# A change to a kernel

A Trainium2 kernel in raw Bass. Each change is traced through the code before it is run; then its result is given, and at the end why.

## The inputs

From the reference program:

~~~python
D_MODEL = 1024
BATCH = 1
SEQ = 512
DEPTH = 1
HEAD_DIM = 64
N_HEADS_A = 8
N_KV_A = 2
N_HEADS_B = 8
N_KV_B = 2
WIDTH_A = N_HEADS_A * HEAD_DIM
WIDTH_B = N_HEADS_B * HEAD_DIM
MIX_WIDTH = WIDTH_A + WIDTH_B
Q_BLOCK = 128
WINDOW = 128
GRID_W = 64
ROPE_THETA = 10000.0
EPS = 1e-6
D_FF = ((8 * D_MODEL + 3 * 256 - 1) // (3 * 256)) * 256
IN_COLS = (N_HEADS_A + 2 * N_KV_A + N_HEADS_B + 2 * N_KV_B) * HEAD_DIM
SPLITS = tuple(int(s) for s in np.cumsum([WIDTH_A, N_KV_A * HEAD_DIM, N_KV_A * HEAD_DIM,
                                           WIDTH_B, N_KV_B * HEAD_DIM])[:])
CHUNK = 64
MIX_WIDTH_2 = D_MODEL
ATTN_WIDTH = MIX_WIDTH_2 // 2
N_HEADS = 8
HEAD_DIM_2 = ATTN_WIDTH // N_HEADS
POOL_WIDTH = MIX_WIDTH_2 - ATTN_WIDTH
POOL_WINDOWS = (2, 4, 8, 16)
N_POOL_GROUPS = len(POOL_WINDOWS)
POOL_GROUP = POOL_WIDTH // N_POOL_GROUPS
IN_WIDTH = 3 * ATTN_WIDTH + N_HEADS + POOL_WIDTH
D_FF_2 = -(-(8 * D_MODEL) // (3 * 256)) * 256
def setup_inputs(seed=0):
    out = dict(first_inputs(seed))
    for name, value in second_inputs(seed + 1).items():
        if name != "x":
            out[name + "_2"] = value
    return out
def setup_inputs(seed=0):
    import zlib
    import numpy as np
    out = dict(_drawn_inputs(seed))
    spreads = {}
    factors = {'sink_b': 8.0}
    for name, (base, spread) in spreads.items():
        noise = np.random.default_rng([zlib.crc32(name.encode()), seed]).standard_normal(out[name].shape)
        drawn = base * np.exp(spread * noise) if base else spread * noise
        out[name] = __import__('jax').numpy.asarray(drawn.astype(out[name].dtype))
    for name, factor in factors.items():
        out[name] = (out[name] * factor).astype(out[name].dtype)
    return out
~~~

## The kernel

This version passes the check below. Parts that the changes do not touch are left out, as marked.

~~~python
import concourse.bass as bass
from concourse import mybir
from contextlib import ExitStack
F32 = mybir.dt.float32
F32R = mybir.dt.float32r
ALU = mybir.AluOpType
ACT = mybir.ActivationFunctionType
AX = mybir.AxisListType
D, S, NT, KD = 1024, 512, 4, 8
HD = 64
FC = 22
EPS = 1e-6
# ... lines 13 to 15 left out
O_RAW, RAW_N, RAW_B = 27648, 3, 4160
# ... lines 17 to 24 left out
class Queue:
    def __init__(self):
        self.items, self.seen, self.sem = [], {}, None
    def wait(self, *after):
        for t in after:
# ... lines 30 to 35 left out
            if self.seen.get(sem.name, 0) < n:
                self.seen[sem.name] = n
                self.items.append((None, sem.handle, n))
    def __call__(self, fn, *after):
        self.wait(*after)
        self.sem.n += 1
        self.items.append((fn, self.sem.handle, 1))
        return (self.sem, self.sem.n)
    def quiet(self, fn, *after):
        self.wait(*after)
        self.items.append((fn, None, 0))
    def dma(self, out, in_, sem, *after):
        self.wait(*after)
        sem.n += 16
        self.items.append((lambda e: e.dma_start(out, in_), sem.handle, 16))
        return (sem, sem.n)
    def last(self):
        return (self.sem, self.sem.n) if self.sem.n else None
    def run(self, eng):
        for fn, sem, n in self.items:
            if fn is None:
                eng.wait_ge(sem, n)
            elif sem is None:
                fn(eng)
            else:
                fn(eng).then_inc(sem, n)
class Slots:
    def __init__(self, slots):
        self.free = [(s, []) for s in slots]
    def take(self):
        return self.free.pop(0)
    def give(self, slot, *tokens):
        self.free.append((slot, list(tokens)))
def build_kernel(nc, a, out, stop=None, dump=None):
# ... lines 70 to 74 left out
    with ctx:
        sp, pe, dve, act, pool = Queue(), Queue(), Queue(), Queue(), Queue()
        queues = dict(pe=pe, dve=dve, act=act, pool=pool)
        def phase(name):
            for k, q in queues.items():
                q.sem = sem(f"{k}_{name}")
        marks = {}
        def now():
            return [q.last() for q in queues.values()]
        XN = at("XN", [128, NT, D], F32, O_XN)
        GR = at("GR", [128, 2, D], F32, O_GR)
        IDF = at("IDF", [128, 128], F32, O_ID)
        IDR = at("IDR", [128, 128], F32R, O_IDR)
        SMC = at("SMC", [128, C_N], F32, O_SM)
        WRK = at("WRK", [128, 512 - C_N], F32, O_SM + 4 * C_N)
        RAW = at("RAW", [128, RAW_N, RAW_B // 4], F32, O_RAW)
        SPL = at("SPL", [128, SPL_N, 2, SPL_B // 8], F32R, O_SPL)
        HT = at("HT", [128, KD, 2, S], F32R, O_H)
        def z(name, shape, dtype, off):
            n = 4
            for s in shape[1:]:
                n *= s
            assert off % 32 == 0 and off + n <= Z_B, (name, off, n, Z_B)
            return at(name, shape, dtype, O_Z + off)
        PS = ctx.enter_context(nc.psum_tensor("PS", [128, 8 * 512], F32))
        def bank(b, n=512, o=0):
            return PS[:, b * 512 + o:b * 512 + o + n]
        banks = Slots(range(8))
# ... lines 103 to 108 left out
        def f(x):
            return x.bitcast(F32)
        def mm(out_, lhsT, rhs, start, stop):
            return lambda e: e.matmul(out_, lhsT, rhs, start=start, stop=stop, skip_group_check=True)
        def mm3(out_, l, r, start, stop, after=(), signal=False):
            (lh, ll), (rh, rl) = l, r
            pe.quiet(mm(out_, lh, rh, start, False), *after)
            pe.quiet(mm(out_, lh, rl, False, False))
            last = mm(out_, ll, rh, False, stop)
            return pe(last) if signal else pe.quiet(last)
        def a_copy(o, i, *after, scale=None):
            if scale is None:
                return act(lambda e: e.activation(o, i, ACT.Copy), *after)
            return act(lambda e: e.activation(o, i, ACT.Copy, scale=scale), *after)
        def a_fn(o, i, func, *after, **kw):
            return act(lambda e: e.activation(o, i, func, **kw), *after)
        def tt(q, o, x, y, op, *after):
            return q(lambda e: e.tensor_tensor(o, x, y, op), *after)
# ... lines 127 to 134 left out
        def zero(q, o, *after):
            return q(lambda e: e.memset(o.bitcast(F32), 0.0), *after)
        o_sem = [sem(f"out{i}") for i in range(2 * NT)]
        def finish(loc=None):
            if loc is not None:
                for n, (name, ap) in enumerate(dump.items()):
                    sp.dma(out[name], ap(loc), o_sem[n], now())
            for s in o_sem:
                sp.wait((s, s.n))
# ... lines 144 to 153 left out
        units, turn_of = [], [0]
# ... lines 155 to 164 left out
        raw_sem = [sem(f"raw{i}") for i in range(RAW_N)]
        raw_free = [None] * RAW_N
        loaded, ready, wstate = {}, {}, dict(load=0, split=0)
        def w_load():
            i = wstate["load"]
            if i >= len(units):
                return
            wstate["load"] += 1
# ... lines 173 to 197 stand in the diff
            return (units[i][2].hi, units[i][2].lo), ready[i]
        def w_done(i, tok, pump=True):
            units[i][2].busy, units[i][2].free = False, tok
            if pump:
                w_split()
        Z_QB, Z_KA, Z_KB, Z_VA, Z_VB, Z_QA = 0, 16384, 24576, 32768, 43008, 53248
        Z_PT, Z_P, Z_MSK, Z_SQ = 69632, 94208, 102400, 103936
# ... lines 205 to 208 left out
        for slot in xo + xd:
            slot.busy = True
        U_IN = plan(a["w1a"], 512)
# ... lines 212 to 220 left out
        U_DN = plan_down(a["wd1"])
        U_FU = plan(a["wfu"], 1040)
        U_V = plan(a["wv"], 1024)
        U_QK = plan(a["wqk"], 1024)
        U_BAND = plan(a["band"], 1024)
        U_WP = plan(a["wpool"], 512)
        U_OUT2 = plan(a["wo2"], 1024)
        U_GU2 = plan(a["wgu2"], 1024)
        U_DN2 = plan_down(a["wd2"])
        def cut(pair, o, n):
            return pair[0][:, o:o + n], pair[1][:, o:o + n]
        def ht(k, o, n):
            return HT[:, k, 0, o:o + n], HT[:, k, 1, o:o + n]
# ... lines 234 to 236 left out
        c_sem = [sem(f"cst{i}") for i in range(6)]
# ... lines 238 to 240 left out
        def load_xt(n, ks):
# ... lines 242 to 250 stand in the diff
        w_load()
        load_xt(3, slice(4, 6))
        QA = z("QA", [128, 8, S], F32R, Z_QA)
        QB = z("QB", [128, 8, S], F32R, Z_QB)
        QBf = z("QBf", [128, 8, S], F32, Z_QB)
        KA = z("KA", [128, 2, 2, S], F32R, Z_KA)
        KB = z("KB", [128, 2, 2, S], F32R, Z_KB)
        VA = z("VA", [128, NT, 2, 320], F32R, Z_VA)
        VB = z("VB", [128, NT, 2, 320], F32R, Z_VB)
# ... lines 260 to 263 left out
        TMP = [z("TMP0", [128, 3, S], F32, 92160), z("TMP1", [128, 3, S], F32, Z_PT),
               z("TMP2", [128, 3, S], F32, Z_PT + 6144)]
        ST = [z("ST0", [128, 8, 128], F32R, 98304), z("ST1", [128, 8, 128], F32R, Z_PT + 12288)]
# ... lines 267 to 277 left out
        t_ht = []
# ... lines 279 to 287 left out
        t_x = [sp.dma(XN[:, i, :], a["x"][i * 128:(i + 1) * 128, :], x_sem[i]) for i in range(NT)]
        t_tab = sp.dma(TABA[:, :, :, :], a["tabA"], c_sem[1])
        t_idf = sp.dma(IDF[:, :], a["ident"], c_sem[2])
        t_tabb = sp.dma(TABB[:, :, :, :], a["tabB"], c_sem[3])
# ... lines 292 to 299 left out
        t_rx = rsqrt(rx, msx, 4, t_a)
# ... lines 301 to 303 left out
        for w, c in ((0, C_QG), (1, C_KG)):
# ... lines 305 to 307 left out
            t_tg.append(tt(pool, TG[:, 2 * w, :, :], TABA[:, 0, :, :], gb, ALU.mult, t_tab, t_smc))
# ... lines 309 to 330 stand in the diff
            after.extend(t_ht)
        heads = lambda x: x.rearrange("p (h d) -> p h d", d=HD)
# ... lines 333 to 362 left out
        def tile(i):
            return slice(i * 128, (i + 1) * 128)
# ... lines 365 to 372 stand in the diff
            assert [b for b, _ in b1] == list(range(b1[0][0], b1[0][0] + NT))
            (s, t_T), (s2, t_T2) = tmp.take(), tmp.take()
            T, KR = TMP[s], TMP[s2][:, 0:2, :].rearrange("p a (i n) -> p (a i) n", n=256)
# ... lines 376 to 389 left out
            def rope(x, t_x, tab, t_tab_, dst, cs):
                t1 = tt(pool, v2(per[1]), v2(x), cs[0].unsqueeze(2).to_broadcast([128, NT, 2, HD]), ALU.mult, t_x,
                        t_tab_)
                t2 = [tt(dve, v2(per[2])[:, :, :, o:o + 32], v2(x)[:, :, :, 32 - o:64 - o],
                         cs[1][:, :, o:o + 32].unsqueeze(2).to_broadcast([128, NT, 2, 32]), ALU.mult, t_x, t_tab_)
# ... lines 395 to 410 stand in the diff
                out_[i] = [th, tl]
            banks.give(b, tl)
        def kv_round(i):
            st, t_S = stage.take()
# ... lines 415 to 421 left out
        def kv_turn(i):
            st, t_s = kv_part[i]
            t, (t_ka[i], t_kb[i]) = turn_halves(ST[st], t_s, [KA[:, :, :, tile(i)].rearrange("p h s t -> p (h s) t"),
                                                              KB[:, :, :, tile(i)].rearrange("p h s t -> p (h s) t")],
                                                (act, act))
            stage.give(st, t)
        b2 = [banks.take() for _ in range(NT)]
# ... lines 429 to 440 stand in the diff
        qa_part = {}
# ... lines 442 to 461 left out
        def q_a_round(i):
            s, t12 = qa_part[i]
            st, t_S = stage.take()
            t_r = tt(dve, TMP[s][:, 0, :], TMP[s][:, 1, :], TMP[s][:, 2, :], ALU.add, t12)
            t = round_heads(heads(TMP[s][:, 0, :]), ST[st], t_r, t_S)
            tmp.give(s, t)
            qa_part[i] = (st, t)
        def q_a_turn(i):
            st, t_s = qa_part[i]
            t, t_qa[i] = turn_halves(ST[st], t_s, [QA[:, 0:4, tile(i)], QA[:, 4:8, tile(i)]], (act, dve))
            stage.give(st, t)
# ... lines 473 to 479 left out
        q_a_rope(0)
# ... lines 481 to 505 stand in the diff
            def span(kind, h):
                ks = [j for i in (2 * h, 2 * h + 1) for j in kind["keys"](i)]
# ... lines 508 to 548 left out
            def step_turn(u):
                kind, p, h, e, i = unit[u]
                d = st[u]
# ... lines 552 to 561 stand in the diff
                                                            IDF[:, :]))(c)
                    if c == len(ks) - 1:
                        t = pe(fn, d["p"], bfree, t_idf)
                    else:
# ... lines 566 to 585 stand in the diff
                if h == 0 and e == 0 and part == 0:
                    ot[0] = banks.take()
                ob, free = ot[0]
                for j in mine:
# ... lines 590 to 599 stand in the diff
# ... lines 600 to 613 left out
        def pairs(kind):
            return [(kind, p, h, e, i) for p in range(4) for h in (0, 1) for e in (0, 1) for i in (2 * h, 2 * h + 1)]
        def mt(k):
            return HT[:, k, 0, :], HT[:, k, 1, :]
        t_mt = [None] * 8
# ... lines 619 to 642 left out
        def qk_scores(Q, K, keys, t_q, t_k):
            def scores(p, e, i, o, free):
                ks = keys(i)
                kk = slice(ks[0] * 128, ks[-1] * 128 + 128)
                q = Q[:, 2 * p + e, tile(i)]
                pe.quiet(mm(o, q, K[:, p // 2, 0, kk], True, False), free, t_q[i], [t_k[j] for j in ks])
                return pe(mm(o, q, K[:, p // 2, 1, kk], False, True))
            return scores
# ... lines 651 to 673 left out
        def q_b_round(i):
            R = QBf[:, 4:8, tile(i)].rearrange("p c (h d) -> p c h d", d=HD)
            dst = lambda o: STB[:, :, o:o + HD].rearrange("p (c h) d -> p c h d", h=2)
            th = a_copy(dst(0), R, t_tb2[0], stb[0], t_ht_free)
            stb[0] = [th, tt(dve, dst(HD), R, f(dst(0)), ALU.subtract, th)]
# ... lines 679 to 694 stand in the diff
        va = lambda V: (lambda p, e, j: tuple(V[:, j, hl, 64 + 128 * (p // 2) - 64 * e:192 + 128 * (p // 2) - 64 * e]
# ... lines 696 to 704 stand in the diff
        ra, rb = work(4), work(4)
        t_r = {}
        def stats_a():
            t_r["a"] = group_rstd(ra, SQSA[:, :], sqa)
            for n in range(2):
                t_gr[n] = sp.dma(GR[:, n, :], a["gain"][n].to_broadcast([128, D]), g_sem[n], now())
            sqb["free"].append(pe.last())
            sqb["sq"] = sqa["sq"]
            for slot in xo:
                slot.busy, slot.free = False, pe.last()
# ... lines 715 to 749 stand in the diff
        HALF = (slice(0, 512), slice(512, 1024))
# ... lines 751 to 757 left out
        def add_normed(i, srcs, gain, t_gain, E, gap, *after):
            cols, sq, t_r_ = row_rstd(srcs, E[:, 1, :], *after)
            gap()
            read, t_xi = [], []
# ... lines 762 to 768 stand in the diff
        def normed(i, t_xi, gain, t_gain, E, gap, *after):
            cols, sq, t_r_ = row_rstd([(XN[:, i, HALF[c]], t_xi[c]) for c in range(2)], E[:, 1, :], *after)
            gap()
            t = [stt(E[:, 1, h], XN[:, i, h], cols[:, 2:3], gain[:, h], ALU.mult, ALU.mult, t_r_, sq, t_gain, *after)
                 for h in HALF]
            ecols.give(cols, t)
            return t
        t_h = [None] * NT
        hbuf = {}
        def turn_h(E, slots):
            def turn_(i):
# ... lines 780 to 786 left out
                t_h[i] = toks
# ... lines 788 to 815 stand in the diff
                    w_done(u, t)
                return t
            def post(fc, bg, bu, tg, tu):
# ... lines 819 to 828 left out
                gp.give(q, th, tl)
# ... lines 830 to 839 stand in the diff
            for fc in range(2, FC):
# ... lines 841 to 845 left out
        def down(u0, G, t_g):
            bs = [[banks.take() for _ in range(2)] for _ in range(NT)]
            toks = {}
            def products(i, c, u, k, first, last, signal):
                pair, t_w = w_get(u)
                b, free = bs[i][c]
                return mm3(bank(b), (G[:, k, 0, tile(i)], G[:, k, 1, tile(i)]), cut(pair, c * 512, 512), first, last,
                           after=[free if first else None, t_w, t_g[k]], signal=signal)
# ... lines 854 to 865 left out
            def m(i):
# ... lines 867 to 896 stand in the diff
            out_part(i, 1, half_b)
# ... lines 898 to 906 stand in the diff
        G = z("G", [128, FC, 2, S], F32R, 8192)
        SG = z("SG", [128, 2, S], F32, 0)
        GP = z("GP", [128, 2, S], F32, 4096)
        t_epi = now()
        t_g = ffn(U_GU, G, SG, GP, [t_attn, t_epi], t_epi, turn_o)
        for n in range(2):
            t_gr[n] = sp.dma(GR[:, n, :], a["gain"][2 + n].to_broadcast([128, D]), g_sem[n], t_epi)
# ... lines 914 to 934 stand in the diff
        t_down = now()
        Z_Q2, Z_K2, Z_V2, Z_X, Z_Y, Z_YH, Z_MK2, Z_R = 0, 16384, 32768, 57344, 59392, 61440, 65536, 67584
# ... lines 937 to 942 left out
        MSK2 = z("MSK2", [128, S], F32, Z_MK2)
        U = z("U", [128, 2, NT, S], F32R, Z_R + 16384)
# ... lines 945 to 947 left out
# ... lines 948 to 956 stand in the diff
                first, last = k == 0, k == KD - 1
                mm3(bank(b0, 264), ht(k, i * 128, 128), cut(pair, o, 264), first, last, after=[f0, t_w, t_h[i]])
                t = mm3(bank(b1_, 256), ht(k, i * 128, 128), cut(pair, o + 264, 256), first, last, after=[f1],
                        signal=last or (i == NT - 1 and k % 2 == 1))
# ... lines 961 to 971 left out
# ... lines 972 to 981 stand in the diff
        t_x0 = [zero(pool, x, t_down) for x in (X2[:, :], YH[:, :, :], V2[:, :, :, :, 64:128])]
# ... lines 983 to 994 left out
# ... lines 995 to 1002 stand in the diff
# ... lines 1003 to 1007 left out
        TL = z("TL", [128, 2, S], F32, 0)
        CH = z("CH", [128, S], F32R, Z_L + 3328)
# ... lines 1010 to 1014 left out
        hi, lo, w2 = CH[rows, :], TL[rows, 0, :], TL[rows, 1, :]
        th = a_copy(hi, crow, t, t_down)
        tl = tt(dve, lo, crow, f(hi), ALU.subtract, th, t_down)
        banks.give(cb, tl)
        t_xy = []
        for dst, c in ((X2, C_M), (Y2, C_M + 3)):
# ... lines 1021 to 1037 left out
            (t_k2 if isk else t_q2)[p] = [th, tl]
# ... lines 1039 to 1047 stand in the diff
            b, free = banks.take()
# ... lines 1049 to 1056 left out
            hi, lo = mt(g)
            th = a_copy(hi, bank(b), t, t_ht_free)
            tl = tt(dve, lo, bank(b), f(hi), ALU.subtract, th, t_ht_free)
# ... lines 1060 to 1067 stand in the diff
            t = mm3(bank(b), cut(pair, g * 128, 128), mt(g), True, True, after=[free, t_w, t_pl[g]], signal=True)
            col = SMC[:, C_PS + g:C_PS + g + 1]
            hi, lo = mt(4 + g)
            th = a_copy(hi, bank(b), t, t_ht_free, scale=col)
            tl = stt(lo, bank(b), col, f(hi), ALU.mult, ALU.subtract, th, t_ht_free)
            banks.give(b, tl)
# ... lines 1074 to 1080 stand in the diff
            for k in range(4):
                pair, t_w = w_get(U_OUT2 + k)
                m = mt(4 + k)
# ... lines 1084 to 1090 stand in the diff
        def pick(h, *after):
# ... lines 1092 to 1094 left out
        keys_c = lambda i: range(i + 1)
# ... lines 1096 to 1110 left out
        pick(0)
# ... lines 1112 to 1118 stand in the diff
        put(0, lambda: band(0))
        put(1, lambda: band(1))
        put(1, lambda: band(2))
        put(2, lambda: band(3))
# ... lines 1123 to 1130 stand in the diff
        phase("o2")
        E = z("E3", [128, 2, 2, D], F32, Z_R)
        e_slots = Slots([0, 1])
        bs = [[banks.take() for _ in range(2)] for _ in range(NT)]
        t_o2 = {}
        def m_o2(i, ks=range(4), by_unit=False):
# ... lines 1137 to 1146 left out
        def add_plain(i, t, bs_i):
            outs = []
            for c, h in enumerate(HALF):
# ... lines 1150 to 1180 stand in the diff
    f = lambda n: np.asarray(inputs[n], dtype=np.float32)
# ... lines 1182 to 1194 left out
    kv = kmajor(np.concatenate([ka_va, kb_vb], axis=1), 1)
    a["w1a"] = c(kv[0:2])
    kv = kv[2:].reshape(3, 2, 128, 512).transpose(0, 2, 1, 3).reshape(3, 128, 1024)
# ... lines 1198 to 1214 left out
        for first in (0, 1):
# ... lines 1216 to 1218 left out
    smc = np.zeros((128, C_N), np.float32)
# ... lines 1220 to 1247 left out
        both = np.stack([np.concatenate([co, co], axis=1), np.concatenate([-si, si], axis=1)])
# ... lines 1249 to 1252 left out
    before, after = np.where(j >= i, 0.0, NEG), np.where(j <= i, 0.0, NEG)
# ... lines 1254 to 1269 left out
~~~

## The check

Each version is built for the chip and then run in the instruction-level simulator with its race detector on. The run must end, and the outputs must be finite and agree with the reference within bounds. A version can fail by a data race, a semaphore race, a deadlock, NaN or inf, wrong values, a read of memory that it has not written, or a refusal by the build. The simulator fills memory that was never written with NaN and refuses most reads of bytes that still belong to an earlier tile.

## Change 1, to the kernel above

~~~diff
--- before.py
+++ after.py
@@ -173,25 +173,42 @@
             src, n, _ = units[i]
             r = i % RAW_N
             loaded[i] = sp.dma(RAW[:, r, 0:n], src, raw_sem[r], raw_free[r])
-        def w_split(on_pool=False):
+        def w_split():
             i = wstate["split"]
             if i >= len(units) or units[i][2].busy:
                 return False
+            assert not wstate.get("open")
             wstate["split"] += 1
             _, n, slot = units[i]
             slot.busy = True
             r = i % RAW_N
             raw, hi, lo = RAW[:, r, 0:n], slot.hi[:, 0:n], slot.lo[:, 0:n]
             th = a_copy(hi, raw, loaded[i], slot.free)
-            if on_pool:
-                tl = [tt(pool, lo[:, c], raw[:, c], f(hi)[:, c], ALU.subtract, loaded[i], th, slot.free)
-                      for c in (slice(0, n // 2), slice(n // 2, n))]
-            else:
-                tl = tt(dve, lo, raw, f(hi), ALU.subtract, loaded[i], th, slot.free)
+            tl = tt(dve, lo, raw, f(hi), ALU.subtract, loaded[i], th, slot.free)
             raw_free[r] = [th, tl]
             ready[i] = [th, tl]
             w_load()
             return True
+        def w_pieces(n_parts=4):
+            u = {}
+            def hi_():
+                i = wstate["split"]
+                assert i < len(units) and not units[i][2].busy and not wstate.get("open")
+                wstate["split"], wstate["open"] = i + 1, True
+                _, n, slot = units[i]
+                slot.busy = True
+                raw = RAW[:, i % RAW_N, 0:n]
+                u.update(i=i, n=n, slot=slot, raw=raw, t=[a_copy(slot.hi[:, 0:n], raw, loaded[i], slot.free)])
+            def lo_(p):
+                w = u["n"] // n_parts
+                c, slot = slice(p * w, (p + 1) * w), u["slot"]
+                u["t"].append(tt(pool, slot.lo[:, c], u["raw"][:, c], f(slot.hi[:, c]), ALU.subtract,
+                                 loaded[u["i"]], u["t"][0], slot.free))
+                if p == n_parts - 1:
+                    raw_free[u["i"] % RAW_N] = ready[u["i"]] = u["t"]
+                    wstate["open"] = False
+                    w_load()
+            return [hi_] + [lambda p=p: lo_(p) for p in range(n_parts)]
         def w_get(i):
             while wstate["split"] <= i:
                 assert w_split(), (i, wstate)
@@ -242,9 +259,9 @@
             t = sp.dma(XT[:, ks, :], a["xT"][:, ks, :], xt_sem[n])
             for k in range(ks.start, ks.stop):
                 t_xt[k] = t
+        t_smc = sp.dma(SMC[:, :], a["smc"], c_sem[0])
         load_xt(0, slice(0, 1))
         w_load()
-        t_smc = sp.dma(SMC[:, :], a["smc"], c_sem[0])
         load_xt(1, slice(1, 2))
         w_load()
         load_xt(2, slice(2, 4))
@@ -309,22 +326,30 @@
             t_tg.append(tt(pool, TG[:, 2 * w + 1, :, :].rearrange("p i (t d) -> p i t d", t=2),
                            TABA[:, 1, :, :].rearrange("p i (t d) -> p i t d", t=2), gs, ALU.mult, t_tab, t_smc))
         def project(u0, sizes, n, outs, b_free, toks):
-            def part(u, k0, m):
+            def chunk(u, k, o, end):
                 pair, t_w = w_get(u)
-                for k in range(k0, k0 + m):
-                    w = cut(pair, (k - k0) * n, n)
+                w, last = cut(pair, o * n, n), k == KD - 1
+                if k == 0:
+                    (th_h, tl_h), (th_w, tl_w) = t_ht[0], t_w
                     for i in range(NT):
-                        last = k == KD - 1
-                        t = mm3(outs[i], ht(k, i * 128, 128), w, k == 0, last,
-                                after=[t_ht[k], t_w, b_free[i] if k == 0 else None],
-                                signal=last or (i == NT - 1 and k == k0 + m - 1))
+                        pe.quiet(mm(outs[i], ht(0, i * 128, 128)[0], w[0], True, False), b_free[i], th_h, th_w)
+                    for i in range(NT):
+                        pe.quiet(mm(outs[i], ht(0, i * 128, 128)[0], w[1], False, False), tl_w)
+                    for i in range(NT):
+                        t = pe(mm(outs[i], ht(0, i * 128, 128)[1], w[0], False, False), tl_h)
+                else:
+                    for i in range(NT):
+                        t = mm3(outs[i], ht(k, i * 128, 128), w, False, last, after=[t_ht[k], t_w],
+                                signal=last or (i == NT - 1 and end))
                         if last:
                             toks[i] = t
-                w_done(u, t)
-            k0, parts = 0, []
-            for n_, m in enumerate(sizes):
-                parts.append(lambda u=u0 + n_, k0=k0, m=m: part(u, k0, m))
-                k0 += m
+                if end:
+                    w_done(u, t, pump=False)
+            k, parts = 0, []
+            for m, size in enumerate(sizes):
+                for o in range(size):
+                    parts.append(lambda u=u0 + m, k=k, o=o, end=o == size - 1: chunk(u, k, o, end))
+                    k += 1
             return parts
         tmp, stage = Slots([0, 1, 2]), Slots([0, 1])
         for _, after in tmp.free[1:] + stage.free[1:]:
@@ -365,8 +390,11 @@
         t_va, t_ka, t_vb, t_kb, t_qa, t_qb = ([None] * NT for _ in range(6))
         b1 = [banks.take() for _ in range(NT)]
         t_c1 = [None] * NT
-        for part in project(U_IN, (1, 1, 2, 2, 2), 512, [bank(b) for b, _ in b1], [fr for _, fr in b1], t_c1):
+        for k, part in enumerate(project(U_IN, (1, 1, 2, 2, 2), 512, [bank(b) for b, _ in b1],
+                                         [fr for _, fr in b1], t_c1)):
             part()
+            if k in (0, 1, 3, 5):
+                w_split()
         kv_part = {}
         def kv_norm():
             K3 = PS[:, b1[0][0] * 512:(b1[0][0] + NT) * 512].rearrange("p (i n) -> p i n", n=512)
@@ -395,16 +423,18 @@
                       for o in (0, 32)]
                 return tt(dve, dst, per[1], per[2], ALU.add, t1, t2)
             t_ra = rope(per[0], t_qn, None, t_tg, KR[:, :, 0:128], (TG[:, 2, :, :], TG[:, 3, :, :]))
+            for i in range(NT):
+                kv(i, [t0, t_qn])
             t_rb_ = rope(B0, [t0, t_ra], None, t_tabb, KR[:, :, 128:256], (TABB[:, 0, :, :], TABB[:, 1, :, :]))
             tmp.give(s, t_rb_)
-            kv_part["r"], kv_part["n"], kv_part["KR"], kv_part["s2"] = [t_ra, t_rb_], [t0, t_qn], KR, s2
-        def kv(i):
+            kv_part["r"], kv_part["KR"], kv_part["s2"] = [t_ra, t_rb_], KR, s2
+        def kv(i, t_read):
             b = b1[i][0]
             rxi = rx[:, i:i + 1]
             tv = []
             for V, o, zt in ((VA, 128, t_zv[0]), (VB, 384, t_zv[1])):
                 dst = V[:, i, 0, 64:320].rearrange("p (h c) -> p h c", c=128)[:, :, 0:HD]
-                tv.append(a_copy(dst, heads(bank(b, 128, o)), kv_part["n"], zt, t_rx, scale=rxi))
+                tv.append(a_copy(dst, heads(bank(b, 128, o)), t_read, zt, t_rx, scale=rxi))
             for V, o, th, out_ in ((VA, 128, tv[0], t_va), (VB, 384, tv[1], t_vb)):
                 dst = lambda hl: V[:, i, hl, 64:320].rearrange("p (h c) -> p h c", c=128)[:, :, 0:HD]
                 tl = stt(dst(1), heads(bank(b, 128, o)), rxi, f(dst(0)), ALU.mult, ALU.subtract, tv)
@@ -429,12 +459,25 @@
         t_c2 = [None] * NT
         parts = project(U_IN + 5, (2, 2, 2, 2), 512, [bank(b) for b, _ in b2], [fr for _, fr in b2], t_c2)
         kv_norm()
-        for n, part in enumerate(parts):
-            part()
-            kv(n)
-            kv_round(n)
-            if n >= 1:
-                kv_turn(n - 1)
+        kv_round(0)
+        parts[0]()
+        parts[1]()
+        kv_round(1)
+        parts[2]()
+        parts[3]()
+        w_split()
+        kv_turn(0)
+        kv_round(2)
+        parts[4]()
+        kv_turn(1)
+        kv_round(3)
+        parts[5]()
+        w_split()
+        kv_turn(2)
+        parts[6]()
+        kv_turn(3)
+        parts[7]()
+        w_split()
         b3 = [banks.take() for _ in range(NT)]
         t_c3 = [None] * NT
         parts3 = project(U_IN + 9, (2, 2, 2, 2), 512, [bank(b) for b, _ in b3], [fr for _, fr in b3], t_c3)
@@ -481,25 +524,40 @@
         parts3[0]()
         q_a_norm(2)
         q_a_rope(1)
-        kv_turn(3)
         q_a_round(0)
+        w_split()
         parts3[1]()
-        q_a_turn(0)
         q_a_norm(3)
         q_a_rope(2)
         q_a_round(1)
+        parts3[2]()
+        parts3[3]()
+        q_a_turn(0)
         q_a_rope(3)
-        parts3[2]()
+        q_a_round(2)
+        w_split()
+        parts3[4]()
         q_a_turn(1)
-        q_a_round(2)
+        q_a_round(3)
+        parts3[5]()
         q_a_turn(2)
-        q_a_round(3)
-        pt_slots, p_slots = Slots([0, 1, 2]), Slots([0, 1, 2, 3])
+        w_split()
+        p_slots = Slots([0, 1, 2, 3])
         ring5 = Slots([work(3) for _ in range(8)])
         nsink = work(8)
         t_nsink = ts(dve, nsink, SMC[:, C_SINK:C_SINK + 8], -1.0, None, ALU.mult, None, t_smc)
         LAG = 3
-        def attend(unit, PT, P, fill):
+        def zero_blocks(places, keys, *after):
+            out_ = []
+            for h in (0, 1):
+                ks = [set(keys(2 * h)), set(keys(2 * h + 1))]
+                js = sorted(ks[0] | ks[1])
+                for q in (0, 1):
+                    for j in js:
+                        if j not in ks[q]:
+                            out_ += [zero(pool, x[:, :, j - js[0], q * 128:(q + 1) * 128], *after) for x in places[h]]
+            return out_
+        def attend(unit, P, fill):
             n_units = len(unit)
             st = [dict() for _ in unit]
             ot = {}
@@ -552,10 +610,10 @@
                 ks = kind["keys"](i)
                 j0, j1 = span(kind, h)
                 if i % 2 == 0:
-                    s, free = pt_slots.take()
-                    d["pt_slot"] = (s, free)
+                    d["pt_slot"] = kind["pt"][h].take()
                 else:
-                    s, free = d["pt_slot"] = st[u - 1]["pt_slot"]
+                    d["pt_slot"] = st[u - 1]["pt_slot"]
+                PT, free = d["pt_slot"]
                 b, bfree = banks.take()
                 for c in range(len(ks)):
                     fn = (lambda c: lambda e_: e_.transpose(bank(b, 128, c * 128), d["pt"][:, c * 128:(c + 1) * 128],
@@ -566,20 +624,16 @@
                         pe.quiet(fn, d["p"], bfree, t_idf)
                 p_slots.give(d["ps"], t)
                 q = (i % 2) * 128
-                dst = lambda hl: PT[:, s, hl, ks[0] - j0:ks[-1] + 1 - j0, q:q + 128]
+                dst = lambda hl: PT[:, hl, ks[0] - j0:ks[-1] + 1 - j0, q:q + 128]
                 blocks = bank(b, d["n"]).rearrange("p (c d) -> p c d", d=128)
-                d["t"] = []
-                for j in range(j0, j1):
-                    if j not in ks:
-                        d["t"].append(zero(pool, PT[:, s, :, j - j0, q:q + 128], free))
                 th = a_copy(dst(0), blocks, t, free)
                 tl = tt(dve, dst(1), blocks, f(dst(0)), ALU.subtract, th, free)
                 banks.give(b, tl)
-                d["t"] += [th, tl]
+                d["t"] = [th, tl]
             def step_pv(u, part):
                 kind, p, h, e, i = unit[u]
                 j0, j1 = span(kind, h)
-                s = st[u]["pt_slot"][0]
+                PT = st[u]["pt_slot"][0]
                 js = list(range(j0, j1))
                 cut_ = (len(js) + 1) // 2
                 mine = js[:cut_] if part == 0 else js[cut_:]
@@ -590,10 +644,10 @@
                     first = h == 0 and e == 0 and j == j0
                     last = j == j1 - 1
                     t = mm3(bank(ob, 256, h * 256), kind["values"](p, e, j),
-                            (PT[:, s, 0, j - j0, :], PT[:, s, 1, j - j0, :]), first, last and h == 1 and e == 1,
+                            (PT[:, 0, j - j0, :], PT[:, 1, j - j0, :]), first, last and h == 1 and e == 1,
                             after=[free, st[u]["t"], st[u - 1]["t"], kind["t_v"]], signal=last)
                 if part == 1:
-                    pt_slots.give(s, t)
+                    kind["pt"][h].give(PT, t, st[u]["pt_slot"][1])
                     if h == 1 and e == 1:
                         banks.give(ob, *kind["done"](p, bank(ob), t))
             for n in range(n_units + LAG + 3):
@@ -679,16 +733,19 @@
         def q_b_turn(i):
             t, t_qb[i] = turn_halves(STB, stb[0], [QB[:, 0:4, tile(i)], QB[:, 4:8, tile(i)]], (act, act))
             stb[0] = [stb[0], t]
-        PT = z("PT", [128, 3, 2, NT, 256], F32R, Z_PT)
+        PTA = [z(f"PTA{n}", [128, 2, NT, 256], F32R, Z_PT + 8192 * n) for n in range(3)]
+        PTB = [z(f"PTB{n}", [128, 2, 3, 256], F32R, Z_PT + 6144 * n) for n in range(4)]
         P = z("P", [128, 4, S], F32, Z_P)
         q_a_turn(3)
-        for sl in pt_slots.free + p_slots.free:
+        pt_a = Slots(PTA)
+        for sl in pt_a.free + p_slots.free:
             sl[1].append(now())
         t_msk = sp.dma(MSK[:, :], a["mask"][:, 0:384], c_sem[4])
         t_ht_free = []
         sqa, sqb = dict(free=[]), dict(free=[])
         def start_b():
-            parts3[3]()
+            parts3[7]()
+            w_split()
             q_b_raw()
             t_ht_free.append(pe.last())
             sqa["free"].append(now())
@@ -696,9 +753,14 @@
                                               for hl in (0, 1)))
         keys_a = lambda i: range(NT)
         keys_b = lambda i: range(max(0, i - 1), min(NT - 1, i + 1) + 1)
-        kind_a = dict(keys=keys_a, scores=qk_scores(QA, KA, keys_a, t_qa, t_ka), values=va(VA), t_v=t_va,
+        pt_b = [Slots(PTB[2:4]), Slots(PTB[0:2])]
+        def zeros_b():
+            t = zero_blocks([PTB[2:4], PTB[0:2]], keys_b, now())
+            for sl in pt_b[0].free + pt_b[1].free:
+                sl[1].extend(t)
+        kind_a = dict(pt=[pt_a, pt_a], keys=keys_a, scores=qk_scores(QA, KA, keys_a, t_qa, t_ka), values=va(VA), t_v=t_va,
                       done=group_norm_chunk(0, SQSA[:, :], sqa, t_ht_free))
-        kind_b = dict(keys=keys_b, scores=qk_scores(QB, KB, keys_b, t_qb, t_kb), values=va(VB), t_v=t_vb,
+        kind_b = dict(pt=pt_b, keys=keys_b, scores=qk_scores(QB, KB, keys_b, t_qb, t_kb), values=va(VB), t_v=t_vb,
                       mask=lambda i: (MSK[:, 128:384] if i == 0 else MSK[:, 0:256] if i == 3 else MSK[:, 0:384], t_msk),
                       sink=lambda h: nsink[:, h:h + 1],
                       done=group_norm_chunk(4, SQSB[:, :], sqb, t_ht_free))
@@ -715,35 +777,46 @@
         bo = [[None, None] for _ in range(NT)]
         t_o = {}
         def out_part(i, part, ks):
+            bo[i][part] = [banks.take() for _ in range(2)]
             for c in range(2):
-                b, free = banks.take()
-                bo[i][part] = (bo[i][part] or []) + [b]
                 for n, (u, k) in enumerate(ks):
-                    pair, t_w = w_get(u)
-                    m = mt(k)
-                    t = mm3(bank(b), (m[0][:, tile(i)], m[1][:, tile(i)]), cut(pair, c * 512, 512), n == 0,
-                            n == len(ks) - 1, after=[free, t_w, t_mt[k]],
-                            signal=n == len(ks) - 1 or (i == NT - 1 and c == 1))
-                    if i == NT - 1 and c == 1:
-                        w_done(u, t, pump=False)
-                t_o[i, part, c] = t
+                    t_o[i, part, c] = out_unit(i, part, c, u, k, n == 0, n == len(ks) - 1, n == len(ks) - 1)
+        def out_unit(i, part, c, u, k, first, last, signal):
+            pair, t_w = w_get(u)
+            m = mt(k)
+            b, free = bo[i][part][c]
+            return mm3(bank(b), (m[0][:, tile(i)], m[1][:, tile(i)]), cut(pair, c * 512, 512), first, last,
+                       after=[free if first else None, t_w, t_mt[k]], signal=signal)
+        def out_3(part, ks):
+            i = NT - 1
+            if bo[i][part] is None:
+                bo[i][part] = [banks.take() for _ in range(2)]
+            for u, k in ks:
+                for c in range(2):
+                    t = t_o[i, part, c] = out_unit(i, part, c, u, k, k % 4 == 0, k % 4 == 3, True)
+                w_done(u, t, pump=False)
         half_a = [(U_OUT + k, k) for k in range(4)]
         half_b = [(U_OUT + k, k) for k in range(4, 8)]
         t_gr = [None, None]
         fill = {}
         def put(n, fn):
             fill.setdefault(n, []).append(fn)
+        put(0, parts3[6])
         put(1, start_b)
         for i in range(NT):
             for n in range(6):
                 put(2 + 7 * i + n, lambda i=i, n=n: rope_piece(i, n))
-            put(8 + 7 * i, lambda i=i: q_b_round(i))
-            put(9 + 7 * i, lambda i=i: q_b_turn(i))
+            put(9 + 7 * i, lambda i=i: q_b_round(i))
+            put(11 + 7 * i, lambda i=i: q_b_turn(i))
         put(32 + LAG + 3, stats_a)
+        at_step = 34 + LAG + 3
         for n in range(4):
-            put(34 + LAG + 3 + 5 * n, lambda: w_split(True))
+            for fn in w_pieces():
+                put(at_step, fn)
+                at_step += 1
         put(64 + LAG + 1, lambda: out_part(0, 0, half_a))
-        attend(pairs(kind_a) + pairs(kind_b), PT, P, fill)
+        put(32 + LAG, zeros_b)
+        attend(pairs(kind_a) + pairs(kind_b), P, fill)
         t_attn = now()
         if stop == "attnB":
             return finish(locals())
@@ -762,7 +835,7 @@
             for c, (src, t) in enumerate(srcs):
                 read.append(stt(E[:, 0, HALF[c]], src, cols[:, 2:3], gain[:, HALF[c]], ALU.mult, ALU.mult,
                                 t_r_, sq, t, t_gain, *after))
-                t_xi.append(tt((dve, pool)[c], XN[:, i, HALF[c]], XN[:, i, HALF[c]], E[:, 0, HALF[c]], ALU.add,
+                t_xi.append(tt(pool if c and i < NT - 1 else dve, XN[:, i, HALF[c]], XN[:, i, HALF[c]], E[:, 0, HALF[c]], ALU.add,
                                read[-1]))
             ecols.give(cols, read)
             return read, t_xi
@@ -788,28 +861,37 @@
             return turn_
         def no_gap():
             pass
-        def split_gap():
-            w_split()
-        def tail(m, m3a, m3b, chain, turn_):
+        def both(gaps):
+            def run():
+                gaps[0]()
+                gaps[1]()
+            return run
+        def tail(m, m3, chain, turn_):
             m(0)
-            chain(0, no_gap)
+            chain(0, [no_gap, no_gap])
             m(1)
-            chain(1, no_gap)
+            chain(1, [no_gap, no_gap])
             m(2)
             turn_(0)
-            m3a()
-            chain(2, split_gap)
-            turn_(1)
-            m3b()
+            m3[0]()
+            def gap():
+                turn_(1)
+                w_split()
+            chain(2, [gap, w_split])
+            m3[1]()
             w_split()
             w_split()
-            chain(3, no_gap)
+            m3[2]()
+            m3[3]()
+            chain(3, [lambda: turn_(2), no_gap])
         def ffn(u0, G, SG, GP, t_low, t_high, turn_):
             sg, gp = Slots([0, 1]), Slots([0, 1])
             t_g = []
-            def products(u, b, free, c0, n, first, last, done):
+            def products(u, b, free, c0, n, first, last, done, mid=None):
                 pair, t_w = w_get(u)
                 for k in range(KD):
+                    if k == 5 and mid:
+                        mid()
                     t = mm3(bank(b, n, c0), cut(pair, k * 128, 128), ht(k, c0, n), first and k == 0, last and k == 7,
                             after=[free, t_w, t_h[c0 // 128:(c0 + n) // 128]], signal=k == 7)
                 if done:
@@ -830,10 +912,8 @@
                 t_g.append([th, tl])
             bs = [banks.take() for _ in range(4)]
             for n in range(4):
-                products(u0 + n, bs[n][0], bs[n][1], 0, 256, True, False, False)
-                if n == 0:
-                    turn_(2)
-            turn_(3)
+                products(u0 + n, bs[n][0], bs[n][1], 0, 256, True, False, False,
+                         mid=(lambda: turn_(3)) if n == 3 else None)
             toks = [products(u0 + n, bs[n][0], None, 256, 256, False, True, True) for n in range(4)]
             for fc in (0, 1):
                 post(fc, bs[2 * fc][0], bs[2 * fc + 1][0], toks[2 * fc], toks[2 * fc + 1])
@@ -867,30 +947,30 @@
                 for c in range(2):
                     for k in range(14, FC):
                         toks[i, c] = products(i, c, u0 + k, k, False, k == FC - 1, k == FC - 1)
-            def m3(ks, last):
+            def m3(ks):
                 for k in ks:
                     for c in range(2):
-                        t = toks[3, c] = products(3, c, u0 + k, k, False, k == last, True)
+                        t = toks[3, c] = products(3, c, u0 + k, k, False, k == 17, True)
                     w_done(u0 + k, t, pump=False)
-            return bs, toks, m, lambda: m3(range(18, FC), 17), lambda: m3(range(14, 18), 17)
+            return bs, toks, m, [lambda ks=ks: m3(ks) for ks in ((18, 19), (20, 21), (14, 15), (16, 17))]
         phase("o1")
         E = z("E", [128, 2, 2, D], F32, Z_PT)
         e_slots = Slots([0, 1])
-        def chain_o1(i, gap):
+        def chain_o1(i, gaps):
             s, free = e_slots.take()
             after = [free, t_attn]
             srcs = []
             for c, h in enumerate(HALF):
-                b = bo[i][0][c]
+                b = bo[i][0][c][0]
                 t = a_copy(E[:, s, 0, h], bank(b), t_o[i, 0, c], t_r["a"], after, scale=ra[:, i:i + 1])
                 banks.give(b, t)
-                b = bo[i][1][c]
+                b = bo[i][1][c][0]
                 t = stt(E[:, s, 0, h], bank(b), rb[:, i:i + 1], E[:, s, 0, h], ALU.mult, ALU.add, t, t_o[i, 1, c],
                         t_r["b"])
                 banks.give(b, t)
                 srcs.append((E[:, s, 0, h], t))
-            _, t_xi = add_normed(i, srcs, GR[:, 0, :], t_gr[0], E[:, s, :, :], gap, after)
-            hbuf[i] = (s, normed(i, t_xi, GR[:, 1, :], t_gr[1], E[:, s, :, :], gap))
+            _, t_xi = add_normed(i, srcs, GR[:, 0, :], t_gr[0], E[:, s, :, :], gaps[0], after)
+            hbuf[i] = (s, normed(i, t_xi, GR[:, 1, :], t_gr[1], E[:, s, :, :], gaps[1]))
         def m_o1(i):
             if i > 0:
                 out_part(i, 0, half_a)
@@ -898,9 +978,9 @@
             if i == 0:
                 t_r["b"] = group_rstd(rb, SQSB[:, :], sqb)
         turn_o = turn_h(E, e_slots)
-        tail(m_o1, lambda: out_part(3, 0, half_a), lambda: out_part(3, 1, half_b), chain_o1, turn_o)
+        tail(m_o1, [lambda p=p, h=h: out_3(p, (half_a, half_b)[p][2 * h:2 * h + 2]) for p in (0, 1) for h in (0, 1)],
+             chain_o1, turn_o)
         if stop == "out1":
-            turn_o(2)
             turn_o(3)
             return finish(locals())
         phase("f1")
@@ -914,21 +994,20 @@
         if stop == "gu1":
             return finish(locals())
         phase("d1")
-        bs, t_dn, m_d, m_d3a, m_d3b = down(U_DN, G, t_g)
+        bs, t_dn, m_d, m_d3 = down(U_DN, G, t_g)
         t_dead = now()
         E = z("E2", [128, 2, 2, D], F32, Z_ED)
         e_slots = Slots([0, 1])
-        def chain_d1(i, gap):
+        def chain_d1(i, gaps):
             s, free = e_slots.take()
             srcs = [(bank(bs[i][c][0]), t_dn[i, c]) for c in range(2)]
-            read, t_xi = add_normed(i, srcs, GR[:, 0, :], t_gr[0], E[:, s, :, :], gap, free, t_dead)
+            read, t_xi = add_normed(i, srcs, GR[:, 0, :], t_gr[0], E[:, s, :, :], gaps[0], free, t_dead)
             for c in range(2):
                 banks.give(bs[i][c][0], read[c])
-            hbuf[i] = (s, normed(i, t_xi, GR[:, 1, :], t_gr[1], E[:, s, :, :], gap))
+            hbuf[i] = (s, normed(i, t_xi, GR[:, 1, :], t_gr[1], E[:, s, :, :], gaps[1]))
         turn_d = turn_h(E, e_slots)
-        tail(m_d, m_d3a, m_d3b, chain_d1, turn_d)
+        tail(m_d, m_d3, chain_d1, turn_d)
         if stop == "d1":
-            turn_d(2)
             turn_d(3)
             return finish(locals())
         phase("p2")
@@ -948,9 +1027,11 @@
         TRI = z("TRI", [128, S], F32, Z_L + 1280)
         CR = z("CR", [128, S], F32, Z_L + 3328)
         bfu = {}
-        def fu(i):
+        def fu(i, mid=None):
             (b0, f0), (b1_, f1) = banks.take(), banks.take()
             for k in range(KD):
+                if k == 4 and mid:
+                    mid()
                 u = U_FU + k // 2
                 pair, t_w = w_get(u)
                 o = (k % 2) * 520
@@ -972,10 +1053,8 @@
             t_z[i] = tz
         t_u, t_z = [None] * NT, [None] * NT
         fu(0)
-        turn_d(2)
         fu(1)
-        fu(2)
-        turn_d(3)
+        fu(2, lambda: turn_d(3))
         fu(3)
         t_down = now()
         t_c = [sp.dma(TRI[:, :], a["tri"], c_sem[1], t_down), sp.dma(MSK2[:, :], a["mask2"], c_sem[4], t_down)]
@@ -995,8 +1074,11 @@
         rows = slice(0, 32)
         bv = [banks.take() for _ in range(NT)]
         t_v = [None] * NT
-        for part in project(U_V, (2, 2, 2, 2), 512, [bank(b) for b, _ in bv], [fr for _, fr in bv], t_v):
+        for k, part in enumerate(project(U_V, (2, 2, 2, 2), 512, [bank(b) for b, _ in bv],
+                                         [fr for _, fr in bv], t_v)):
             part()
+            if k % 2:
+                w_split()
         t_v2 = []
         for i in range(NT):
             o = [V2[:, i, hl, :, :].rearrange("p c (s d) -> p c s d", d=HD)[:, :, ::2, :] for hl in (0, 1)]
@@ -1039,9 +1121,17 @@
         t_ht_free = pe.last()
         phase("c")
         P = z("P2", [128, 4, S], F32, Z_R)
-        PT = z("PT2", [128, 3, 2, NT, 256], F32R, Z_R + 8192)
-        for sl in pt_slots.free + p_slots.free:
+        PTC = [[z(f"PTC{n}", [128, 2, 2, 256], F32R, Z_R + 8192 + 4096 * n) for n in range(2)],
+               [z(f"PTC{n}", [128, 2, NT, 256], F32R, Z_R + 8192 * n) for n in (2, 3)]]
+        pt_c = [Slots(x) for x in PTC]
+        for sl in pt_c[0].free + pt_c[1].free + p_slots.free:
             sl[1].append(now())
+        def zeros_c(h):
+            places = [[], []]
+            places[h] = PTC[h]
+            t = zero_blocks(places, lambda i: range(i + 1), now())
+            for sl in pt_c[h].free:
+                sl[1].extend(t)
         t_pl, t_xp = [None] * 4, [[None, None] for _ in range(NT)]
         def band(g):
             (gen, t_gen), (fst, t_fst) = w_get(U_BAND), w_get(U_BAND + 1)
@@ -1060,8 +1150,8 @@
             banks.give(b, tl)
             t_pl[g] = [th, tl]
             if g == 3:
-                w_done(U_BAND, t)
-                w_done(U_BAND + 1, t)
+                w_done(U_BAND, t, pump=False)
+                w_done(U_BAND + 1, t, pump=False)
         def pool_mix(g):
             pair, t_w = w_get(U_WP)
             b, free = banks.take()
@@ -1074,7 +1164,7 @@
             t_mt[4 + g] = [th, tl]
             t_pl[g] = t
             if g == 3:
-                w_done(U_WP, t)
+                w_done(U_WP, t, pump=False)
         def out_pool(g):
             i, c = g // 2, g % 2
             b, free = banks.take()
@@ -1084,7 +1174,7 @@
                 t = mm3(bank(b), (m[0][:, tile(i)], m[1][:, tile(i)]), cut(pair, c * 512, 512), k == 0, k == 3,
                         after=[free, t_w, t_mt[4 + k]], signal=k == 3 or g == 7)
                 if g == 7:
-                    w_done(U_OUT2 + k, t)
+                    w_done(U_OUT2 + k, t, pump=False)
             t_xp[i][c] = tt(dve, XN[:, i, HALF[c]], XN[:, i, HALF[c]], bank(b), ALU.add, t)
             banks.give(b, t_xp[i][c])
         t_yh = [None, None]
@@ -1112,7 +1202,8 @@
         pick(1)
         for n in range(2):
             t_gr[n] = sp.dma(GR[:, n, :], a["gain"][4 + n].to_broadcast([128, D]), g_sem[n], t_down)
-        kind_c = dict(keys=keys_c, scores=scores_c, mask=lambda i: (MSK2[:, S - 128 * (i + 1):], t_c[1]),
+        zeros_c(0)
+        kind_c = dict(pt=pt_c, keys=keys_c, scores=scores_c, mask=lambda i: (MSK2[:, S - 128 * (i + 1):], t_c[1]),
                       values=lambda p, e, j: tuple(V2[:, j, hl, p, 64 * e:64 * e + 128] for hl in (0, 1)),
                       t_v=[t_v2, t_x0], done=pair_c)
         fill = {}
@@ -1123,8 +1214,15 @@
         for g in range(4):
             put(3 + g, lambda g=g: pool_mix(g))
         for g in range(8):
-            put(8 + 3 * g, lambda g=g: out_pool(g))
-        attend(pairs(kind_c), PT, P, fill)
+            put(8 + 2 * g, lambda g=g: out_pool(g))
+        for at_step in (4, 5, 6):
+            put(at_step, w_split)
+        at_step = 23
+        for n in range(4):
+            put(at_step, w_split)
+            at_step += 3
+        put(3, lambda: zeros_c(1))
+        attend(pairs(kind_c), P, fill)
         t_attn = now()
         if stop == "attn2":
             return finish(locals())
@@ -1150,31 +1248,30 @@
                 outs.append(tt(dve, XN[:, i, h], XN[:, i, h], bank(bs_i[c][0]), ALU.add, t[i, c], t_xp[i][c]))
                 banks.give(bs_i[c][0], outs[-1])
             return outs
-        def chain_o2(i, gap):
+        def chain_o2(i, gaps):
             s, free = e_slots.take()
             t_xi = add_plain(i, t_o2, bs[i])
-            hbuf[i] = (s, normed(i, t_xi, GR[:, 0, :], t_gr[0], E[:, s, :, :], gap, free, t_attn))
+            hbuf[i] = (s, normed(i, t_xi, GR[:, 0, :], t_gr[0], E[:, s, :, :], both(gaps), free, t_attn))
         turn_o2 = turn_h(E, e_slots)
-        tail(m_o2, lambda: m_o2(3, range(0, 2), True), lambda: m_o2(3, range(2, 4), True), chain_o2, turn_o2)
+        tail(m_o2, [lambda k=k: m_o2(3, (k,), True) for k in range(4)], chain_o2, turn_o2)
         if stop == "out2":
-            turn_o2(2)
             turn_o2(3)
             return finish(locals())
         phase("f2")
         t_epi = now()
         t_g = ffn(U_GU2, G, SG, GP, [t_attn, t_epi], t_epi, turn_o2)
         phase("d2")
-        bs, t_dn, m_d, m_d3a, m_d3b = down(U_DN2, G, t_g)
+        bs, t_dn, m_d, m_d3 = down(U_DN2, G, t_g)
         t_dead = now()
         E = z("E4", [128, 2, 2, D], F32, Z_ED)
         e_slots = Slots([0, 1])
-        def chain_d2(i, gap):
+        def chain_d2(i, gaps):
             s, free = e_slots.take()
             t_xi = add_plain(i, t_dn, bs[i])
-            t_n = normed(i, t_xi, GR[:, 1, :], t_gr[1], E[:, s, :, :], gap, free, t_dead)
+            t_n = normed(i, t_xi, GR[:, 1, :], t_gr[1], E[:, s, :, :], both(gaps), free, t_dead)
             e_slots.give(s, [sp.dma(out[0, tile(i), h], E[:, s, 1, h], o_sem[2 * i + c], t_n[c])
                              for c, h in enumerate(HALF)])
-        tail(m_d, m_d3a, m_d3b, chain_d2, lambda i: None)
+        tail(m_d, m_d3, chain_d2, lambda i: None)
         finish()
 def pack(inputs):
     import numpy as np
~~~

### Trace

1. Hunks in order.
 - `w_split` loses `on_pool`; new `w_pieces` gives one Act copy and four Pool subtractions per weight unit (RAW slot, unit slot, `raw_free`, `ready`).
 - The `t_smc` load moves ahead of `load_xt(0)`.
 - `project` is cut into one part per k; k = 0 is issued as three runs of four matmuls; `w_done(pump=False)`.
 - The projection loops get explicit `w_split` calls; `kv(i)` moves inside `kv_norm`; the kv and q_a rounds and turns are re-spaced.
 - `zero_blocks` replaces the per-turn zeroing. PT becomes PTA (3 × 8192 B), PTB (4 × 6144 B), PTC (2 × 4096 B and 2 × 8192 B), with slots per kind and per h.
 - `out_part` is split into `out_unit` and `out_3`; fills are re-timed; `zeros_b` goes at `32 + LAG`.
 - `add_normed` uses DVE for the last row; `tail` takes four m3 pieces and two gaps; `turn_(2)` moves into `chain(3)`, and `turn_(3)` goes inside a products or `fu` call.
 - `zeros_c`, pool fills at stride 2, and `w_split` fills are added.

2. `w_pieces`. `at_step = 34 + LAG + 3` = 40; four units × five functions fill steps 40 to 59. Can `w_split` run while `open` is set? The printed fills in that range are only these, and `out_part` calls `w_get` at 68. `stats_a`, at 38, clears `xo` busy first. The subtractions wait on `u["t"][0]`, the Act copy; the list is published at p = 3, before `w_load` reuses `raw_free`. All operands are SBUF, legal for Pool. Closed.

3. `project` k = 0. `(th_h, tl_h), (th_w, tl_w) = t_ht[0], t_w`: U_IN and U_V units come from `w_split`, whose `ready[i] = [th, tl]` has two entries. The structure of `t_ht[0]` is on left-out lines. Each bank gets start on hi·hi, then hi·lo after `tl_w`, then lo·hi after `tl_h`. Four separate banks are interleaved, so no start clears another group's bits. For U_V, HT's second contents were already awaited by `fu` through `t_h[i]` on the same PE queue. Closed.

4. Parts count. U_IN has 1+1+2+2+2 = 8 parts; `parts` runs 0 to 7; `parts3` runs 0 to 5 inline, 6 at fill 0, 7 in `start_b`. All eight are issued, in order. Closed.

5. `kv` inside `kv_norm`: banks are given back before the `t_rb_` rope reads B0. Is B0 a PSUM view? Its definition is left out. The V copies wait on `[t0, t_qn]`, and the rope on B0 waits on t0, which fits an SBUF copy made by t0. Not settled by a printed line; no finding.

6. `tail`. e_slots: chain0 takes 0, chain1 takes 1, `turn_(0)` gives 0, chain2 takes 0, its first gap gives 1 through `turn_(1)`, chain3 takes 1, then `turn_(2)` runs. No take meets an empty list. Banks in o1: after m(2) four are held; `m3[0]` takes two more; `chain(2)` gives four back at emission before its gap; `m3[2]` takes two. Closed. `fu(2, turn_d(3))` sets `t_h[3]` before `fu(3)`. Closed.

7. PTC. h = 0 slots lie at Z_R+8192 to 16384, h = 1 slots at Z_R+16384 to 32768, on top of U. Does `zeros_c(1)` overwrite U while the band matmuls read it? Band fills are at 0, 1, 1, 2; `zeros_c(1)` is at 3 and waits on `now()`, which includes those PE reads. The first h = 1 unit is u = 4, and its turn comes LAG later, at 7. Closed.

8. PTA against PTB. Both cover Z_PT + 0 to 24576, ending at Z_P = 94208. Kind A has 4·2·2·2 = 32 units, so 16 pairs. The Slots list is FIFO, so pair m takes PTA[m mod 3]; pair 15 (units 30 and 31) takes PTA0, bytes 0 to 8192. Its layout is hl·4096 + j·1024 + q·4.

9. The zero writes. `zero_blocks([PTB[2:4], PTB[0:2]], keys_b, now())`. For h = 0: js 0,1,2, i = 0 lacks 2, so PTB2 and PTB3 are zeroed at index 2, columns 0:128. For h = 1: js 1,2,3, i = 3 lacks 1, so PTB0 and PTB1 are zeroed at index 0, columns 128:256, both hl. PTB0: bytes 512–1024 and 3584–4096. PTB1 (base 6144): 6656–7168 and 9728–10240. The first three ranges lie inside PTA0: hl 0 j 0, hl 0 j 3 and hl 1 j 2, each the query half of unit 31.

10. Is PTA0 finished with when the zeros are issued? `put(32 + LAG, zeros_b)` is step 35. The body of `for n in range(n_units + LAG + 3)` is left out. Its last n is (n_units − 1) + LAG + 3, so the last action on a unit seemingly falls LAG + 3 after its scores; for unit 31 that is 37. `stats_a`, which needs the last A chunk, sits at 38, which agrees. A turn at offset LAG puts `step_turn(31)` at 34 and `step_turn(32)` at 35. `zeros_b` must precede that turn, since it extends only slots still in `pt_b[0].free`. So `step_pv(31, 0)` and `step_pv(31, 1)` would be issued after `zeros_b`.

11. What orders those reads against the zeros? The zeros wait on `now()`, the last tokens at step 35, which cannot hold a PE instruction issued later. PV waits on `[free, st[u]["t"], st[u - 1]["t"], kind["t_v"]]`; `d["t"] = [th, tl]` are the Act copy and DVE subtraction from turn 31, with no Pool zero among them. Part 1 of the PV reads j 2 and 3 of PTA0, both hl: bytes 2048–4096 and 6144–8192, holding two zeroed ranges. So even part 1 alone conflicts. The Trainium architecture page states that engines run in parallel and meet only through semaphores. The Pool write and the PE read are unordered.

12. Does B's slot use make it worse? Unit 34 is h = 1 and takes PTB0; its `free` holds only the zero tokens, so its Act copy is also not tied by the slot to pair 15's PV. h = 0 uses PTB2 and PTB3, from byte 12288 up, disjoint from PTA0, and their zeros at 35 touch only PTA1 and PTA2. Pair 14 (PTA2) has its second PV part at up to 29 + 6 = 35, possibly also after the fill: PTB2's zeros at 14336–14848 lie in PTA1, and at 17408–17920 in PTA2.

13. Weighing. Steps 2 to 7 leave nothing firm. The fault of steps 9 to 11 is missed only if the left-out loop issues PV of unit 31 before the fill of step 35, which the loop bound and the placing of `stats_a` speak against. Wrong values could also come, if the zeros land early, but the race detector should stop first. The forecast is a data race between Pool's memset through PTB0/PTB1 and PE's PV reads of PTA0.

Verdict before the run: it fails with a data race (chance of passing: 17 in 100).

### Result

The version failed with a data race.

~~~text
RaceCondition: Single-core race (core 0)
WRITE(PTB0_91) without proper synchronization with prior op READ(PTA0_88) which is PE instruction #769, but this WRITE is only synchronized with PE instructions through #764.
Prior Instruction I-1639 :  PE Matmult out=[dt.float32@PS_set+1280:[[4096, 128], [1, 256]]] in=[dt.float32r@PTA0_88_set:[[2048, 128], [1, 256]], dt.float32r@VA_72_set+448:[[2560, 128], [1, 128]]] start_tensor_calc=False stop_tensor_calc=False tile_size=(128, 128) tile_position=(0, 0) 
Current Instruction I-10970 :  PL Memset out=[dt.float32@PTB0_91_set+128:[[1536, 128], [768, 2], [1, 128]]] mode=Const constant=0  update:S[pool_p1]++1
~~~

## Trying a fix

Steps 9 to 11 found it. The Memset on PTB0_91 is `zeros_b`'s h = 1 zero; PE instruction #769 reads PTA0_88 at j 0 for PV of unit 31, beyond the #764 that the Memset's wait covers. The h = 1 zeros need issue after that PV.

~~~diff
--- before.py
+++ after.py
@@ -755,7 +755,9 @@
         keys_b = lambda i: range(max(0, i - 1), min(NT - 1, i + 1) + 1)
         pt_b = [Slots(PTB[2:4]), Slots(PTB[0:2])]
-        def zeros_b():
-            t = zero_blocks([PTB[2:4], PTB[0:2]], keys_b, now())
-            for sl in pt_b[0].free + pt_b[1].free:
+        def zeros_b(h):
+            places = [[], []]
+            places[h] = (PTB[2:4], PTB[0:2])[h]
+            t = zero_blocks(places, keys_b, now())
+            for sl in pt_b[h].free:
                 sl[1].extend(t)
         kind_a = dict(pt=[pt_a, pt_a], keys=keys_a, scores=qk_scores(QA, KA, keys_a, t_qa, t_ka), values=va(VA), t_v=t_va,
@@ -816,5 +818,6 @@
                 at_step += 1
         put(64 + LAG + 1, lambda: out_part(0, 0, half_a))
-        put(32 + LAG, zeros_b)
+        put(32 + LAG, lambda: zeros_b(0))
+        put(34 + LAG, lambda: zeros_b(1))
         attend(pairs(kind_a) + pairs(kind_b), P, fill)
         t_attn = now()
~~~

Pairs of units repeat every two steps. PTB2 and PTB3 were zeroed at step 35 with no race reported against pair 14, so step 37 is likely after the PV of pair 15 and before unit 34 takes PTB0. Then `now()` covers every PTA0 read, and both h = 1 slots carry the zero tokens. The left-out loop order and a later fault in the retimed second half are the risks. Chance of passing: 77 in 100.

The patched version passed the check.

The pass confirms separate zeroing per h, with the h = 1 zeros at step 37; the patched version was not run on a chip. It cures the fault and keeps the early zeroing, giving up two steps of room for PTB0 and PTB1. The forecast's "before unit 34 takes PTB0" is false: units 32 to 35 are h = 0, and unit 36 takes PTB0. The loop order was guessed from left-out lines.

## Why change 1 failed

The code's rule decides it: `now()` holds the latest token that each of the PE, DVE, Act and Pool queues has signalled in the current phase, and only part 1 of a PV signals its last matmul, so a PV still to be issued is not covered, nor is a quiet part 0 after which PE has signalled nothing yet. Before the change each zero waited on its slot's `free`, the token of that slot's last PV. A chip would be exposed too: the architecture page calls unsynchronised access by parallel engines a real hazard.

The trace in hindsight. Steps 9 to 11 decided it and reached the reported pair. One claim of step 12 is false: "unit 34 is h = 1 and takes PTB0"; `pairs` gives four units per h, so units 32 to 35 are h = 0 and the first h = 1 unit is 36.

Step 10's issue order is a guess on the left-out loop. Step 12's doubt about pair 14 under the PTB2 zeros is settled: the patched version keeps the h = 0 zeros at step 35 and passes. Its pass also settles B0 in step 5 and the `t_ht[0]` pair in step 3, which rested on unseen lines, and step 7's timing, since the fill of `zeros_c(1)` stays at 3.

To carry over. When new buffers overlay old ones and are first written behind a `now()`-style wait, find the last use of every overlapped byte range and check that this wait, or an earlier wait of the writing queue, holds a token that was signalled by that use or, where the use is a compute instruction, by a later compute instruction of the same engine; a DMA's use needs the DMA's own token, and quiet matmuls after the last signal are not covered.
